# Rework of the gated-sigmoid tiling: three shared 64 KiB slots, products packed in place over consumed input, and a new set of kept waits

A Trainium2 kernel in Tile, reviewed for correctness before it was run.

## The reference

~~~python
import numpy as np
def setup_inputs():
    return {
        "x": np.random.randn(8192, 8192).astype(np.float32),
    }
def reference(x: np.ndarray) -> np.ndarray:
    a, b = np.split(x, 2, axis=-1)
    return a * (1 / (1 + np.exp(-b)))
import numpy as _np_drawn
_drawn = setup_inputs
def setup_inputs():
    _np_drawn.random.seed(32211537)
    return _drawn()
~~~

## The kernel before

This version passed the check below.

~~~python
from contextlib import ExitStack
import concourse.bass as bass
import concourse.tile as tile
from concourse import mybir
from concourse._compat import with_exitstack
def _tiles(ctx, tc, x, out):
    nc = tc.nc
    P = nc.NUM_PARTITIONS
    fp32 = mybir.dt.float32
    SIG = mybir.ActivationFunctionType.Sigmoid
    n_rows, n_cols = x.shape
    half = n_cols // 2
    R = 2
    SLOTS = 2
    n_tiles = n_rows // (P * R)
    x_t = x.rearrange("(n p r) m -> n p (r m)", p=P, r=R)
    out_t = out.rearrange("(n p r) m -> n p (r m)", p=P, r=R)
    pool = ctx.enter_context(tc.tile_pool(name="io", bufs=1))
    xs = [pool.tile([P, R * n_cols], fp32, name=f"x_sb{k}") for k in range(SLOTS)]
    os = [pool.tile([P, R * half], fp32, name=f"o_sb{k}") for k in range(SLOTS)]
    whole = [(0, 8)]
    fourths = [(0, 2), (2, 4), (4, 6), (6, 8)]
    loads = [whole] * n_tiles
    works = [whole] * n_tiles
    stores = [whole] * n_tiles
    behind = [0] * n_tiles
    works[0] = works[-1] = stores[-1] = fourths
    behind[-1] = 1
    def meet(a, b):
        return a[0] < b[1] and b[0] < a[1]
    traced = [[] for _ in range(SLOTS)]
    load_of, mul_of, store_of = {}, {}, {}
    def place(i, ins, *needs):
        kept = {n.ins.name for n in needs}
        for e in traced[i % SLOTS]:
            if e.ins.name not in kept:
                tc.declare_no_dep(ins.ins, e.ins, reason="follows from the waits that are kept")
        traced[i % SLOTS].append(ins)
        tc.keep_in_program_order(ins)
        return ins
    def load(i):
        for lo, hi in loads[i]:
            c = slice(lo * n_cols // 4, hi * n_cols // 4)
            ins = nc.sync.dma_start(out=xs[i % SLOTS][:, c], in_=x_t[i, :, c])
            free = [m for w, m in mul_of.get(i - SLOTS, []) if meet(w, (lo, hi))]
            load_of.setdefault(i, []).append(((lo, hi), place(i, ins, *free)))
    def store(i, lo, hi):
        c = slice(lo * half // 4, hi * half // 4)
        ins = nc.scalar.dma_start(out=out_t[i, :, c], in_=os[i % SLOTS][:, c])
        done = [m for w, m in mul_of[i] if meet(w, (lo, hi))]
        store_of.setdefault(i, []).append(((lo, hi), place(i, ins, *done)))
    def work(i, lo, hi):
        rows = xs[i % SLOTS].rearrange("p (r h m) -> p r h m", r=R, h=2)
        packed = os[i % SLOTS].rearrange("p (r m) -> p r m", r=R)
        if hi - lo == 4 * R:
            r, c = slice(0, R), slice(0, half)
        else:
            r = slice(lo // 4, lo // 4 + 1)
            c = slice(lo % 4 * half // 4, (lo % 4 + hi - lo) * half // 4)
        b = rows[:, r, 1, c]
        landed = [s for w, s in load_of[i] if meet(w, (lo, hi))]
        sig = place(i, nc.scalar.activation(out=b, in_=b, func=SIG), *landed)
        mul = nc.vector.tensor_mul(out=packed[:, r, c], in0=rows[:, r, 0, c], in1=b)
        gone = [s for w, s in store_of.get(i - SLOTS, []) if meet(w, (lo, hi))]
        mul_of.setdefault(i, []).append(((lo, hi), place(i, mul, sig, *gone)))
    for i in range(SLOTS):
        load(i)
    for i in range(n_tiles):
        due = list(stores[i])
        for k, (lo, hi) in enumerate(works[i]):
            work(i, lo, hi)
            ready = works[i][k - behind[i]][1] if k >= behind[i] else 0
            while k < len(works[i]) - 1 and due and due[0][1] <= ready:
                store(i, *due.pop(0))
        if i + SLOTS < n_tiles:
            load(i + SLOTS)
        for lo, hi in due:
            store(i, lo, hi)
def _launch_early(nc):
    SP = mybir.EngineType.SP
    entry, body = (b.instructions for b in nc.main_func.blocks[:2])
    load = next(i for i in body if i.engine == SP and i.opcode == "DMACopy")
    assert not load.sync_info.on_wait
    body.remove(load)
    where = next(k for k, i in enumerate(entry) if i.engine == SP and i.opcode == "Drain")
    entry.insert(where, load)
def _close_on_sync(nc):
    SP, POOL = mybir.EngineType.SP, mybir.EngineType.Pool
    ACT = mybir.EngineType.Activation
    block = nc.main_func.blocks[2].instructions
    waits = block[0]
    assert waits.engine == SP and waits.opcode == "Drain" and len(waits.sync_info.on_wait) > 1
    pool = [i for i in block if i.engine == POOL]
    drain1, gather1, release1, reset, clear, drain2, gather2, release2 = pool
    assert reset.is_reset_sema and clear.opcode == "ISA"
    others = [i for i in block[1:] if i.engine != POOL]
    arrive = [i for i in others[: len(others) // 2] if i.opcode == "Drain"]
    assert len(arrive) == 4
    body = nc.main_func.blocks[1].instructions
    last = [i for i in body if i.engine == ACT and i.opcode == "DMACopy"][-1].sync_info.on_update[0].id
    final = [w for w in waits.sync_info.on_wait if w.id == last]
    assert len(final) == 1
    def event(engine, wait, update=()):
        return mybir.InstEventSemaphore(
            name=nc.get_next_instruction_name(),
            engine=engine,
            debug=waits.debug,
            sync_info=mybir.SyncInfo(on_wait=[wait], on_update=list(update)),
        )
    n = len(block)
    for lo, hi in ((reset.reset_range_start, last), (last + 1, reset.reset_range_stop)):
        if lo < hi:
            nc.gpsimd.sem_clear(range(lo, hi))
    clears = block[n:]
    assert clears and all(i.opcode == "ISA" for i in clears)
    back = mybir.SyncUpdate(
        sync_type="semaphore",
        id=last,
        ant_name=final[0].ant_name,
        update_mode="sem-sub-imm",
        update_value=final[0].wait_value,
        update_reg=None,
    )
    block[:] = [
        *arrive,
        drain1,
        gather1,
        *(event(POOL, w) for w in waits.sync_info.on_wait if w.id != last),
        reset,
        *clears,
        drain2,
        event(SP, final[0], [back]),
    ]
@with_exitstack
def kernel_body(
    ctx: ExitStack,
    tc: tile.TileContext,
    x: bass.AP,
    out: bass.AP,
):
    nc = tc.nc
    with ExitStack() as pools:
        _tiles(pools, tc, x, out)
    tc.close()
    tc.compile()
    _launch_early(nc)
    _close_on_sync(nc)
_INS = ['x']
_OUTS = [((8192, 4096), 'float32')]
def kernel(**inputs):
    import numpy as _np
    import concourse.bacc as _bacc
    import concourse.tile as _tile
    from concourse import mybir as _mybir
    from concourse.bass_utils import run_bass_kernel_spmd as _run
    nc = _bacc.Bacc("TRN2", target_bir_lowering=False, num_devices=1)
    arrays, args = {}, []
    for name in _INS:
        a = _np.ascontiguousarray(inputs[name])
        if a.dtype.kind in "iu":
            a = a.astype(_np.int64)
        arrays[f"in_{name}_dram"] = a
        args.append(nc.dram_tensor(f"in_{name}_dram", a.shape, _mybir.dt.from_np(a.dtype), kind="ExternalInput").ap())
    for i, (shape, dtype) in enumerate(_OUTS):
        dt = _mybir.dt.from_np(_np.dtype(dtype))
        args.append(nc.dram_tensor(f"out_{i}_dram", shape, dt, kind="ExternalOutput").ap())
    with _tile.TileContext(nc) as tc:
        kernel_body(tc, *args)
    r = _run(nc, [arrays], core_ids=[0])
    got = tuple(r.results[0][f"out_{i}_dram"] for i in range(len(_OUTS)))
    return got[0]
~~~

## The change

The kernel drops its separate output buffers and keeps three 64 KiB slots per partition. Four rows per partition form a group. The products of both halves are packed into the slot of the first half, over bytes already consumed, so that one 8 MiB store writes a whole group. The second half always passes through slot 1, while first halves alternate between slots 0 and 2. Waits are pruned to the few that imply the rest, and the first and last groups are cut finer to shorten fill and tail.

~~~diff
--- before.py
+++ after.py
@@ -9,74 +9,76 @@
     fp32 = mybir.dt.float32
     SIG = mybir.ActivationFunctionType.Sigmoid
     n_rows, n_cols = x.shape
     half = n_cols // 2
-    R = 2
-    SLOTS = 2
-    n_tiles = n_rows // (P * R)
-    x_t = x.rearrange("(n p r) m -> n p (r m)", p=P, r=R)
-    out_t = out.rearrange("(n p r) m -> n p (r m)", p=P, r=R)
+    quarter = half // 2
+    R, H = 2, 2
+    n_groups = n_rows // (P * R * H)
+    x_t = x.rearrange("(g p h r) m -> g h p (r m)", p=P, h=H, r=R)
+    out_t = out.rearrange("(g p q) m -> g p (q m)", p=P, q=H * R)
     pool = ctx.enter_context(tc.tile_pool(name="io", bufs=1))
-    xs = [pool.tile([P, R * n_cols], fp32, name=f"x_sb{k}") for k in range(SLOTS)]
-    os = [pool.tile([P, R * half], fp32, name=f"o_sb{k}") for k in range(SLOTS)]
-    whole = [(0, 8)]
-    fourths = [(0, 2), (2, 4), (4, 6), (6, 8)]
-    loads = [whole] * n_tiles
-    works = [whole] * n_tiles
-    stores = [whole] * n_tiles
-    behind = [0] * n_tiles
-    works[0] = works[-1] = stores[-1] = fourths
-    behind[-1] = 1
-    def meet(a, b):
-        return a[0] < b[1] and b[0] < a[1]
-    traced = [[] for _ in range(SLOTS)]
+    slots = [pool.tile([P, R * n_cols], fp32, name=f"x_sb{k}") for k in range(3)]
+    traced = [[] for _ in slots]
     load_of, mul_of, store_of = {}, {}, {}
-    def place(i, ins, *needs):
+    def slot(g, h):
+        return 1 if h else 2 * (g % 2)
+    def place(touched, ins, *needs):
         kept = {n.ins.name for n in needs}
-        for e in traced[i % SLOTS]:
-            if e.ins.name not in kept:
-                tc.declare_no_dep(ins.ins, e.ins, reason="follows from the waits that are kept")
-        traced[i % SLOTS].append(ins)
+        seen = set()
+        for k in touched:
+            for e in traced[k]:
+                if e.ins.name not in kept | seen:
+                    seen.add(e.ins.name)
+                    tc.declare_no_dep(ins.ins, e.ins, reason="follows from the waits that are kept")
+            traced[k].append(ins)
         tc.keep_in_program_order(ins)
         return ins
-    def load(i):
-        for lo, hi in loads[i]:
-            c = slice(lo * n_cols // 4, hi * n_cols // 4)
-            ins = nc.sync.dma_start(out=xs[i % SLOTS][:, c], in_=x_t[i, :, c])
-            free = [m for w, m in mul_of.get(i - SLOTS, []) if meet(w, (lo, hi))]
-            load_of.setdefault(i, []).append(((lo, hi), place(i, ins, *free)))
-    def store(i, lo, hi):
-        c = slice(lo * half // 4, hi * half // 4)
-        ins = nc.scalar.dma_start(out=out_t[i, :, c], in_=os[i % SLOTS][:, c])
-        done = [m for w, m in mul_of[i] if meet(w, (lo, hi))]
-        store_of.setdefault(i, []).append(((lo, hi), place(i, ins, *done)))
-    def work(i, lo, hi):
-        rows = xs[i % SLOTS].rearrange("p (r h m) -> p r h m", r=R, h=2)
-        packed = os[i % SLOTS].rearrange("p (r m) -> p r m", r=R)
-        if hi - lo == 4 * R:
-            r, c = slice(0, R), slice(0, half)
-        else:
-            r = slice(lo // 4, lo // 4 + 1)
-            c = slice(lo % 4 * half // 4, (lo % 4 + hi - lo) * half // 4)
-        b = rows[:, r, 1, c]
-        landed = [s for w, s in load_of[i] if meet(w, (lo, hi))]
-        sig = place(i, nc.scalar.activation(out=b, in_=b, func=SIG), *landed)
-        mul = nc.vector.tensor_mul(out=packed[:, r, c], in0=rows[:, r, 0, c], in1=b)
-        gone = [s for w, s in store_of.get(i - SLOTS, []) if meet(w, (lo, hi))]
-        mul_of.setdefault(i, []).append(((lo, hi), place(i, mul, sig, *gone)))
-    for i in range(SLOTS):
-        load(i)
-    for i in range(n_tiles):
-        due = list(stores[i])
-        for k, (lo, hi) in enumerate(works[i]):
-            work(i, lo, hi)
-            ready = works[i][k - behind[i]][1] if k >= behind[i] else 0
-            while k < len(works[i]) - 1 and due and due[0][1] <= ready:
-                store(i, *due.pop(0))
-        if i + SLOTS < n_tiles:
-            load(i + SLOTS)
-        for lo, hi in due:
-            store(i, lo, hi)
+    def load(g, h, needs=(), parts=1):
+        width = R * n_cols // parts
+        k = slot(g, h)
+        for j in range(parts):
+            c = slice(j * width, (j + 1) * width)
+            ins = place([k], nc.sync.dma_start(out=slots[k][:, c], in_=x_t[g, h][:, c]), *needs)
+            for r in range(R) if parts == 1 else [j]:
+                load_of[g, h, r] = ins
+    def work(g, h, k):
+        r, c = k // 2, k % 2 * quarter
+        of, to = slot(g, h), slot(g, 0)
+        a = slots[of][:, r * n_cols + c : r * n_cols + c + quarter]
+        b = slots[of][:, r * n_cols + half + c : r * n_cols + half + c + quarter]
+        at = (h * R + r) * half + c
+        sig = place([of], nc.scalar.activation(out=b, in_=b, func=SIG), load_of[g, h, r])
+        mul = nc.vector.tensor_mul(out=slots[to][:, at : at + quarter], in0=a, in1=b)
+        over = {(0, 2): [mul_of.get((g, 0, 1))], (1, 0): [mul_of.get((g, 0, 3))]}.get((h, k), [])
+        mul_of[g, h, k] = place(sorted({of, to}), mul, sig, *over)
+    def store(g, lo, hi, done):
+        c = slice(lo * quarter, hi * quarter)
+        k = slot(g, 0)
+        ins = place([k], nc.scalar.dma_start(out=out_t[g][:, c], in_=slots[k][:, c]), done)
+        store_of.setdefault(g, []).append(ins)
+    load(0, 0, parts=2)
+    load(0, 1)
+    load(1, 0)
+    for g in range(n_groups):
+        first, final = g == 0, g == n_groups - 1
+        for k in range(4):
+            work(g, 0, k)
+            if first and k == 1:
+                store(g, 0, 2, mul_of[g, 0, 1])
+        if final:
+            store(g, 0, 2, mul_of[g, 0, 1])
+            store(g, 2, 4, mul_of[g, 0, 3])
+        for k in range(4):
+            work(g, 1, k)
+            if final and k > 0:
+                store(g, 3 + k, 4 + k, mul_of[g, 1, k - 1])
+        if final:
+            store(g, 7, 8, mul_of[g, 1, 3])
+            break
+        load(g + 1, 1, [mul_of[g, 1, 3]])
+        store(g, 2 if first else 0, 8, mul_of[g, 1, 3])
+        if g + 2 < n_groups:
+            load(g + 2, 0, store_of[g])
 def _launch_early(nc):
     SP = mybir.EngineType.SP
     entry, body = (b.instructions for b in nc.main_func.blocks[:2])
     load = next(i for i in body if i.engine == SP and i.opcode == "DMACopy")
~~~

## The check

The check is the build for the chip, then a run in the instruction-level simulator with its race detector on. The run must end, and the outputs must be finite and agree with the reference within bounds. The ways it can end:

A. it passes
B. a data race: two accesses to the same memory (SBUF, PSUM or DRAM) that nothing orders, a PSUM bank conflict among them
C. a semaphore race: a wait that different increments can meet, or an increment or clear that is not ordered with a wait and can change what the wait sees
D. deadlock or hang: instructions wait on each other for ever, whether the build finds the cycle, the simulator stops, or the run times out
E. NaN or inf turns up in an output or on the way
F. wrong values: finite, but they differ from the reference by more than the check allows
G. a read of memory that was never written or still holds another tile's data, or an access out of bounds
H. the build refuses the kernel: no space, an operand or instruction that the hardware rules do not allow, or a check of the builder such as low-precision accumulation
I. the chip stops the program with an error

## The review, before the run

**Layout.** With `R, H = 2, 2`, `n_groups` is 8192/512 = 16. Input row `g*512 + p*4 + h*2 + r` goes to output `q = h*2 + r`, and `at = (h * R + r) * half + c` packs the same order, so indices agree. Three slots of 64 KiB make 192 KiB per partition, the same total as before (2×64 + 2×32). Stores cover columns 0..16384 exactly once in each group: 0–2 and 2–8 in group 0; one store in groups 1–14; 0–2, 2–4 and four single quarters in group 15. Every stored byte has been written.

**Overwrites inside a group (columns of slot(g,0)).**
- Products (0,0) and (0,1) land on their own `a`.
- (0,2) writes 4096:6144, the `b` that (0,0) read. (0,3) writes 6144:8192, the `b` of (0,1).
- (1,0) and (1,1) write the `a` of (0,2) and (0,3). (1,2) and (1,3) write their `b`.
- Each overwritten operand belongs to an earlier multiply on the same engine, so values are right in program order. The sigmoid that wrote those bytes is ordered, because the earlier multiply waited for it.

**The place of least trust: `over`.** `place` adds no wait. It only spares the named instruction from `declare_no_dep`.
- (0,2) keeps (0,1), yet (0,1) touches 2048:4096 and 6144:8192, while (0,2) touches 4096:6144, 8192:10240 and 12288:14336. They share no byte.
- The real overlap, with (0,0), is declared away. (1,0) keeping (0,3) has the same shape.
- If dependencies are tracked by byte range, neither wait exists, and only VectorE program order separates the old read from the new write.
- Every such pair is a write after a read on one in-order engine, with at least one multiply between. No VectorE instruction reads what an earlier one wrote.
- The Trainium skill's "VectorE: DVE Perf Modes" measures stale data for same-engine read-after-write, a different hazard. It also reports that one intervening operation removes that one.
- Values are therefore safe. What remains open is whether the race detector demands a semaphore for a same-engine write after read.

**Slot 1.** `load(g + 1, 1, [mul_of[g, 1, 3]])` waits for the last multiply reading slot 1. Earlier multiplies complete before it, and each waited for its sigmoid. The overlap is real, so this wait exists.

**Slots 0 and 2.** `load(g + 2, 0, store_of[g])` keeps every store of group g, including both of group 0. The last store waits for `mul_of[g, 1, 3]`, which follows all sigmoids and multiplies of the group. The early store of group 0 reads 0:4096, which nothing rewrites before that load. The final group's stores each wait for the multiply that ends their range.

**Sigmoid and operands.** Each sigmoid keeps `load_of[g, h, r]`, and the two-part first load is indexed by `r` correctly. The multiply's read of `a` is ordered through its sigmoid, as before.

**Deadlock.** SP issues (0,0)×2, (0,1), (1,0), then for each group `load(g+1,1)` and `load(g+2,0)`. The first of these needs multiplies fed by loads already issued. The second needs stores that ACT issues without needing that load. No cycle.

**DMA semaphores.** There are 33 loads and 22 stores. If the eight hardware DMA semaphores are taken in turn, `load(g+1,1)` reuses that of store(g-3), already observed through `load(g-1,0)`. The other reuses, including the tail's six stores, also meet completed transfers.

**Launch and closing.** The first load still has no wait, so `_launch_early` holds. The last ACT DMA is store(15, 7–8). SP cannot have observed it, so `_close_on_sync` finds its one wait and subtracts the full value. The other closing waits stay on Pool before the clears.

**Numerics.** The same sigmoid and fp32 product, with `out` equal to `in0` element for element in the first row and disjoint from the inputs otherwise.

Every cross-engine hazard is closed by a kept wait on overlapping bytes. The remaining doubt is the same-engine write after read, where program order is probably accepted.

A 0.56, B 0.33, C 0.03, D 0.02, E 0.01, F 0.02, G 0.01, H 0.02, I 0.00

Forecast: A

## The result

The version failed with a data race.

~~~text
RaceCondition: Single-core race (core 0)
WRITE(x_sb0_58) without proper synchronization with prior op READ(x_sb0_58) which is DVE instruction #3, but this WRITE is only synchronized with DVE instructions through #2.
Prior Instruction I-71 : DVE TensorTensor wait:S[Activation_49]>=3 out=[dt.float32@x_sb0_58_set+4096:[[16384, 128], [1, 2048]]] in=[dt.float32@x_sb0_58_set+8192:[[16384, 128], [1, 2048]], dt.float32@x_sb0_58_set+12288:[[16384, 128], [1, 2048]]] op=AluOpType.mult  update:S[DVE_49]++1
Current Instruction I-75 : DVE TensorTensor wait:S[Activation_49]>=5 out=[dt.float32@x_sb0_58_set+8192:[[16384, 128], [1, 2048]]] in=[dt.float32@x_sb1_59_set:[[16384, 128], [1, 2048]], dt.float32@x_sb1_59_set+4096:[[16384, 128], [1, 2048]]] op=AluOpType.mult  update:S[DVE_49]++1
~~~

## The repair

A later version passed the same check. Against the failing version:

~~~diff
--- before.py
+++ after.py
@@ -6,6 +6,7 @@
 def _tiles(ctx, tc, x, out):
     nc = tc.nc
     P = nc.NUM_PARTITIONS
+    DEP = mybir.DependencyInfo(mybir.DependencyClass.Sync, mybir.DependencyReason.DATA)
     fp32 = mybir.dt.float32
     SIG = mybir.ActivationFunctionType.Sigmoid
     n_rows, n_cols = x.shape
@@ -46,10 +47,13 @@
         a = slots[of][:, r * n_cols + c : r * n_cols + c + quarter]
         b = slots[of][:, r * n_cols + half + c : r * n_cols + half + c + quarter]
         at = (h * R + r) * half + c
-        sig = place([of], nc.scalar.activation(out=b, in_=b, func=SIG), load_of[g, h, r])
+        over = {(0, 2): [mul_of.get((g, 0, 1))], (1, 0): [mul_of.get((g, 0, 3))]}.get((h, k), [])
+        sig = nc.scalar.activation(out=b, in_=b, func=SIG)
+        place([of], sig, load_of[g, h, r], *over)
+        for m in over:
+            tc.add_manual_dep(sig.ins, m.ins.name, DEP, reason="read before the product goes over it")
         mul = nc.vector.tensor_mul(out=slots[to][:, at : at + quarter], in0=a, in1=b)
-        over = {(0, 2): [mul_of.get((g, 0, 1))], (1, 0): [mul_of.get((g, 0, 3))]}.get((h, k), [])
-        mul_of[g, h, k] = place(sorted({of, to}), mul, sig, *over)
+        mul_of[g, h, k] = place(sorted({of, to}), mul, sig)
     def store(g, lo, hi, done):
         c = slice(lo * quarter, hi * quarter)
         k = slot(g, 0)
~~~

## Which parts matter

Each of these was run through the same check:

- only the part of the repair at lines 9 to 9 (from `fp32 = mybir.dt.float32`) of the failing version: failed with a data race, as before

## Why

**The pair the tool names.** Both offsets and wait values can be counted from `work`. In group 0 the sigmoids and multiplies are each numbered 1 to 4 for the first half and 5 to 8 for the second.

- I-71 waits for `S[Activation_49]>=3` and reads `+8192` and `+12288`. That is `work(0, 0, 2)`: r = 1, c = 0, so `a` is 8192:10240. It is the third multiply, "DVE instruction #3".
- I-75 waits for `>=5`, reads `x_sb1` at 0 and 4096, and writes `+8192`. That is `work(0, 1, 0)`, with `at = (1 * 2 + 0) * 4096 = 8192`.

The fifth multiply therefore overwrites the `a` operand of the third, on the same engine.

**Why no wait covers it.** `place` calls `declare_no_dep` for every traced instruction that is not named, so the real dependency of (1,0) on (0,2) is cancelled. The line with `over` names (0,3) in its place, meaning a wait for multiply 4 that would imply multiply 3. A name in `place` only spares an edge that already exists. Multiply (0,3) touches 6144:8192, 10240:12288 and 14336:16384, and none of these meets 8192:10240. There was no edge to spare, and I-75 prints only its Activation wait.

**Why "through #2".** This part is inferred from the code. In group 0, `store(g, 0, 2, mul_of[g, 0, 1])` stands on the ACT queue between sigmoids 2 and 3 and waits for multiply 2. Any multiply that waits for sigmoid 3 or later thus knows multiplies 1 and 2 are finished. This also explains why (0,2) over the read of (0,0) was not reported first in group 0. Groups 1 to 15 have no such store at that point, so by the code that pair is equally unordered there; no message shown names it.

**The repair.** The cure is `tc.add_manual_dep(sig.ins, m.ins.name, DEP, ...)`, which creates a synchronising edge whether or not bytes overlap.

- Sigmoid (0,2) now waits for multiply (0,1). Multiply (0,2) waits for that sigmoid, so multiplies (0,0) and (0,1) are complete before it. Multiply (0,3) inherits this through the later sigmoid on ACT.
- Sigmoid (1,0) waits for multiply (0,3), so all four first-half multiplies are finished before any second-half product is written.

Those two edges cover all six overwrites in every group. This is real ordering through ACT, not a suppressed report.

**The other lines.** Moving `over` above the sigmoid only makes it available there. Dropping `*over` from the multiply's `place` removes names that kept nothing. In the sigmoid's `place`, `*over` spares the (0,2) pair from `declare_no_dep`. For (1,0) it does nothing, because multiply (0,3) is not in `traced[1]`. Whether the repair would hold without `*over` is not run.

The definition of `DEP` alone was run and failed as before, as expected of an unused name. The hunk in `work` cannot stand without that definition (not run).

**Not settled.** No run shows whether naming the truly overlapping multiplies in `over` would also pass, with VectorE waiting on its own semaphore.

## On a chip

Probably only the checker objects: VectorE's queue is in order, each pair is a write after a read, and at least one multiply stands between the two. The Trainium skill's "VectorE: DVE Perf Modes" measures stale data for same-engine read-after-write and says one intervening operation removes it. It gives no measurement for write-after-read, and no chip run is shown, so harm is not strictly excluded.

## The review in hindsight

The review found the cause and chose another letter. It worked out that (0,2) and (0,1) "share no byte", that (1,0) keeping (0,3) "has the same shape", and that, if dependencies are tracked by byte range, "only VectorE program order separates the old read from the new write". It then closed with "program order is probably accepted", giving A 0.56 and B 0.33.

The unsupported step was that closing guess. The review had kept values and check apart, and left open "whether the race detector demands a semaphore for a same-engine write after read", but it gave no ground for leaning towards acceptance.

Two things in the printed code argued against that step. The earlier, passing version never relied on VectorE order for a reused buffer: its multiplies reused `os` only behind `gone`, a kept wait on a store, so its pass was no evidence that program order is accepted. And the `over` line exists only to order one multiply behind another on the same engine. Once those two kept names were shown to be empty, the plan's own ordering was missing.

Following ACT's queue in group 0 would have given the exact pair. The early store covers multiplies 1 and 2, and nothing covers multiply 3 before multiply 5.

## What to carry to other kernels

When a kernel cancels tracked dependencies on SBUF tiles and keeps a few by name, check byte by byte that each kept pair really overlaps; between compute instructions on fixed slices, as here, a kept name with no overlap creates no wait. Where one wait is to stand in for several and its pair has no tracked dependency, as here where it shares no byte, the edge has to be added explicitly, as the repair does; check too that it implies each wait it replaces. In changes that compute in place over consumed input, list every same-engine overwrite too: here the race detector rejected a write after a read on VectorE that only program order separated.
